# A change to a kernel

A Trainium2 kernel in Tile. Each change is traced through the code before it is run; then its result is given, and at the end why.

## The inputs

From the reference program:

~~~python
D_MODEL = 2048
BATCH = 1
SEQ = 256
DEPTH = 1
CHUNK = 64
D_MIX = D_MODEL
D_MLSTM = D_MIX // 2
MLSTM_HEADS = 4
MLSTM_HEAD_DIM = D_MLSTM // MLSTM_HEADS
D_RGLRU = D_MIX - D_MLSTM
RG_BLOCKS = 8
RG_BLOCK_DIM = D_RGLRU // RG_BLOCKS
CONV_WIDTH = 4
RG_C = 8.0
D_FF = 5632
FFN_WEIGHT = 0.5
ALPHA = float((2 * DEPTH) ** 0.25)
BETA = float((8 * DEPTH) ** -0.25)
LN_EPS = 1e-5
N_SUBLAYERS = 3
IN_COLS = 4 * D_MLSTM + 2 * MLSTM_HEADS + 2 * D_RGLRU
kernel_name = "hybrid_mlstm_rglru_macaron_block"
_drawn_inputs = setup_inputs
def setup_inputs(seed: int = 0) -> dict:
    key = jax.random.key(seed)
    ks = jax.random.split(key, 24)
    nrm = jax.random.normal
    f32 = jnp.float32
    x = nrm(ks[0], (BATCH, SEQ, D_MODEL), f32)
    c = nrm(ks[1], (BATCH, D_MODEL), f32)
    w_ada = nrm(ks[2], (DEPTH, D_MODEL, N_SUBLAYERS * 3 * D_MODEL), f32) * D_MODEL ** -0.5
    b_ada = 0.01 * nrm(ks[3], (DEPTH, N_SUBLAYERS * 3 * D_MODEL), f32)
    ffn1_w13 = nrm(ks[4], (DEPTH, D_MODEL, 2 * D_FF), f32) * D_MODEL ** -0.5
    ffn1_w2 = nrm(ks[5], (DEPTH, D_FF, D_MODEL), f32) * (D_FF ** -0.5 * BETA)
    w_in = nrm(ks[6], (DEPTH, D_MODEL, IN_COLS), f32) * D_MODEL ** -0.5
    f_start = 4 * D_MLSTM + MLSTM_HEADS
    b_in = 0.01 * nrm(ks[7], (DEPTH, IN_COLS), f32)
    b_in = b_in.at[:, f_start:f_start + MLSTM_HEADS].add(
        jnp.linspace(3.0, 6.0, MLSTM_HEADS, dtype=f32))
    mlstm_norm_g = 1.0 + 0.02 * nrm(ks[8], (DEPTH, MLSTM_HEADS, MLSTM_HEAD_DIM), f32)
    rg_conv_w = nrm(ks[9], (DEPTH, CONV_WIDTH, D_RGLRU), f32) * CONV_WIDTH ** -0.5
    rg_conv_b = 0.01 * nrm(ks[10], (DEPTH, D_RGLRU), f32)
    rg_wa = nrm(ks[11], (DEPTH, RG_BLOCKS, RG_BLOCK_DIM, RG_BLOCK_DIM), f32) * RG_BLOCK_DIM ** -0.5
    rg_ba = 0.01 * nrm(ks[12], (DEPTH, D_RGLRU), f32)
    rg_wx = nrm(ks[13], (DEPTH, RG_BLOCKS, RG_BLOCK_DIM, RG_BLOCK_DIM), f32) * RG_BLOCK_DIM ** -0.5
    rg_bx = 0.01 * nrm(ks[14], (DEPTH, D_RGLRU), f32)
    a_pow = jax.random.uniform(ks[15], (DEPTH, D_RGLRU), f32, 0.9, 0.999)
    p = a_pow ** (1.0 / RG_C)
    rg_lambda = jnp.log(p) - jnp.log1p(-p)
    w_out = nrm(ks[16], (DEPTH, D_MIX, D_MODEL), f32) * (D_MIX ** -0.5 * BETA)
    ffn2_w13 = nrm(ks[17], (DEPTH, D_MODEL, 2 * D_FF), f32) * D_MODEL ** -0.5
    ffn2_w2 = nrm(ks[18], (DEPTH, D_FF, D_MODEL), f32) * (D_FF ** -0.5 * BETA)
    ln_g = 1.0 + 0.02 * nrm(ks[19], (DEPTH, N_SUBLAYERS, D_MODEL), f32)
    ln_b = 0.01 * nrm(ks[20], (DEPTH, N_SUBLAYERS, D_MODEL), f32)
    return {"x": x, "c": c, "w_ada": w_ada, "b_ada": b_ada,
            "ffn1_w13": ffn1_w13, "ffn1_w2": ffn1_w2,
            "w_in": w_in, "b_in": b_in, "mlstm_norm_g": mlstm_norm_g,
            "rg_conv_w": rg_conv_w, "rg_conv_b": rg_conv_b,
            "rg_wa": rg_wa, "rg_ba": rg_ba, "rg_wx": rg_wx, "rg_bx": rg_bx,
            "rg_lambda": rg_lambda, "w_out": w_out,
            "ffn2_w13": ffn2_w13, "ffn2_w2": ffn2_w2,
            "ln_g": ln_g, "ln_b": ln_b}
def setup_inputs(seed=0):
    import zlib
    import numpy as np
    out = dict(_drawn_inputs(seed))
    spreads = {}
    factors = {'b_ada': 4.294,
     'mlstm_norm_g': 8.0,
     'rg_conv_b': 8.0,
     'rg_ba': 8.0,
     'rg_bx': 8.0,
     'ln_b': 2.912}
    for name, (base, spread) in spreads.items():
        noise = np.random.default_rng([zlib.crc32(name.encode()), seed]).standard_normal(out[name].shape)
        drawn = base * np.exp(spread * noise) if base else spread * noise
        out[name] = __import__('jax').numpy.asarray(drawn.astype(out[name].dtype))
    for name, factor in factors.items():
        out[name] = (out[name] * factor).astype(out[name].dtype)
    return out
~~~

## The kernel

This version passes the check below. Parts that the changes do not touch are left out, as marked.

~~~python
from contextlib import ExitStack, contextmanager
from functools import partial
from itertools import chain
import numpy as np
import concourse.bass as bass
import concourse.tile as tile
from concourse import mybir
from concourse._compat import with_exitstack
from concourse.masks import make_identity
F32 = mybir.dt.float32
F32R = mybir.dt.float32r
AF = mybir.ActivationFunctionType
ALU = mybir.AluOpType
P = 128
D = 2048
S = 256
KT = D // P
NT = S // P
DFF = 5632
NFF = DFF // P
H = 4
DH = 256
CW = 4
RG_C = 8.0
ALPHA = float(2.0 ** 0.25)
EPS = 1e-5
GRP = 8
STAGES = (2, 3, 4, 7)
RAMP = 32
EARLY = (0, 1, 2)
RAMP_RATE = (0.75, 0.67, 0.88, 0.6)
FFN1_RATE = 0.74
MIX_RATE = dict(o=1.2, x=0.8, g=0.4, v=0.4, k=1.25, q=0.5, heads=0.0, out=1.0)
FFN2_RATE = 0.58
MIXED = (2, 3, 4)
MOD_ACT = (3, 2)
SLOT = 2176
AFF = 1536
NORM_DVE = 1024
@with_exitstack
def block_kernel(ctx: ExitStack, tc: tile.TileContext, a: dict, out: bass.AP):
    nc = tc.nc
    cst = ctx.enter_context(tc.tile_pool(name="cst", bufs=1))
    big = ctx.enter_context(tc.tile_pool(name="big", bufs=1))
    wp = ctx.enter_context(tc.tile_pool(name="wp", bufs=1))
    psp = ctx.enter_context(tc.tile_pool(name="psp", bufs=8, space=bass.MemoryType.PSUM))
    sm = ctx.enter_context(tc.tile_pool(name="sm", bufs=4))
    ph = ctx.enter_context(tc.tile_pool(name="ph", bufs=1))
    dram = ctx.enter_context(tc.tile_pool(name="dram", bufs=1, space=bass.MemoryType.DRAM))
    def slot(name, dtype=F32):
        return ph.tile([P, SLOT], dtype, tag="slot", bufs=6, name=name)
    def spare():
        return [slot(w, F32R)[:, 0:2048] for w in ("sh", "sl")]
    def bank(name):
        return psp.tile([P, 512], F32, tag="ps", name=name)
    def raw_tile(name):
        return wp.tile([P, 2048], F32, tag="raw", bufs=4, name=name)
    credit = [0.0, 0.0]
    fine = [False]
    def load(src, name, into=None):
        tick()
        raw = raw_tile("r" + name)
        nc.sync.dma_start(raw, src)
        return raw, name, into
    def split(tile, act, low):
        raw, name, into = tile
        hi, lo = into() if into else [wp.tile([P, 2048], F32R, tag=w, bufs=3, name=w[0] + name) for w in ("hi", "lo")]
        step = 512 if fine[0] else 2048
        cols = [slice(c, c + step) for c in range(0, 2048, step)]
        for w in cols:
            act.copy(cut(hi, w), like(raw[:, w], hi))
        for w in cols:
            low.tensor_sub(cut(lo, w), like(raw[:, w], lo), cut(hi, w).bitcast(F32))
        return hi, lo
    def load_w(src, name, into=None):
        return split(load(src, name, into), nc.scalar, nc.vector)
    def cut(t, w):
        return t[:, w] if len(t.shape) == 2 else t[:, w.start // P:w.stop // P, :]
    def like(ap, t):
        return ap if len(t.shape) == 2 else ap.rearrange("p (a b) -> p a b", b=P)
    class Pinned:
        def __init__(self, engine):
            self.engine = engine
            self.last = None
        def __getattr__(self, op):
            def issue(*args, **kw):
                self.last = getattr(self.engine, op)(*args, **kw)
                tc.keep_in_program_order(self.last)
                return self.last
            return issue
    V, A, G, T = (Pinned(e) for e in (nc.vector, nc.scalar, nc.gpsimd, nc.tensor))
    marks = []
    @contextmanager
    def marked():
        with ExitStack() as stack:
            for m in marks:
                stack.enter_context(tc.issue_after(m))
            marks.clear()
            yield
    @contextmanager
    def behind():
        with ExitStack() as stack:
            for e in (V, A, G):
                stack.enter_context(tc.issue_after(e.last.ins))
            yield
    ident = cst.tile([P, P], F32, name="ident")
    make_identity(nc, ident)
    mhalf = cst.tile([P, 1], F32, name="mhalf")
    nc.gpsimd.memset(mhalf, -0.5)
    def rows_of(ps, col):
        for k in range(4):
            nc.tensor.transpose(ps[:, k * P:(k + 1) * P], col[:, k:k + 1].to_broadcast([P, P]), ident)
    scb = big.tile([P, D], F32, tag="scb", name="scb")
    sc = cst.tile([P, KT], F32, name="sc")
    nc.scalar.dma_start(sc, a["c"])
    nc.scalar.activation(sc, sc, AF.Silu)
    for n in range(4):
        ps = bank(f"pc{n}")
        rows_of(ps, sc[:, 4 * n:4 * n + 4])
        nc.scalar.copy(scb[:, n * 512:(n + 1) * 512], ps)
    x = big.tile([P, NT, D], F32, tag="x", name="x")
    u2 = big.tile([P, KT, 2, S], F32R, name="u2")
    uh, ul = u2[:, :, 0, :], u2[:, :, 1, :]
    badac = cst.tile([P, 3, 3, KT], F32, name="badac")
    adac = cst.tile([P, 3, 3, KT], F32, name="adac")
    modc = adac[:, :, 0:2, :]
    gate = big.tile([P, D], F32, tag="gate", name="gate")
    todo = list(enumerate(_ada_tiles()))
    def ada_tile(vec=nc.vector, raw=None):
        i, (s, j, kt) = todo.pop(0)
        if raw is None:
            raw = raw_tile(f"ada{i}")
        nc.sync.dma_start(raw, a["w_ada"][i])
        vec.tensor_tensor_reduce(raw, raw, scb, 1.0, badac[:, s, j, kt:kt + 1], ALU.mult, ALU.add,
                                       adac[:, s, j, kt:kt + 1])
    def ada_until(s, j, kt):
        while any(key == (s, j, kt) for _, key in todo):
            ada_tile()
    def tick():
        credit[0] += credit[1]
        while todo and credit[0] >= 1.0:
            credit[0] -= 1.0
            ada_tile()
    def gate_rows(s, weight):
        pt = bank(f"adag{s}")
        nc.tensor.transpose(pt[0:KT, 0:P], adac[:, s, 2, :], ident)
        row = sm.tile([KT, P], F32, tag="grow", bufs=1, name=f"grow{s}")
        nc.scalar.mul(row, pt[0:KT, 0:P], weight)
        line = dram.tile([1, D], F32, name=f"line{s}")
        nc.gpsimd.dma_start(line.rearrange("o (k p) -> (o k) p", p=P), row)
        nc.gpsimd.dma_start(gate, line.to_broadcast([P, D]))
    def rstd_of(var, name):
        v = sm.tile([P, 1], F32, tag="ve", name="ve" + name)
        nc.gpsimd.tensor_scalar_add(v, var, EPS)
        r = sm.tile([P, 1], F32, tag="rs", name="rs" + name)
        nc.gpsimd.tensor_tensor(r, v, mhalf, op=ALU.pow)
        return r
    def stats_of(src, name, vec=nc.vector):
        st = sm.tile([P, 4, 6], F32, tag="st", name="st" + name)
        for n in range(4):
            vec.bn_stats(st[:, n, :], src[:, n * 512:(n + 1) * 512])
        return st
    def aggr(st, name, vec=nc.vector):
        mv = sm.tile([P, 2], F32, tag="mv", name="mv" + name)
        vec.bn_aggr(mv, st.rearrange("p a b -> p (a b)"))
        return mv, rstd_of(mv[:, 1:2], name)
    def moments(st, nm, vec=nc.vector):
        mv, r = aggr(st, nm, vec)
        b = sm.tile([P, 1], F32, tag="nb", name="nb" + nm)
        nc.scalar.mul(b, mv[:, 0:1], -1.0)
        nc.scalar.activation(b, b, AF.Copy, scale=r)
        return mv, r, b
    def normed(st, t, n, nm, on_vector=0):
        mv, r, b = moments(st, nm)
        for k in range(0, D, 512):
            c = slice(k, k + 512)
            if k < on_vector:
                nc.vector.tensor_scalar(n[:, c], x[:, t, c], mv[:, 0:1], r, op0=ALU.subtract, op1=ALU.mult)
            else:
                nc.scalar.activation(n[:, c], x[:, t, c], AF.Identity, bias=b, scale=r)
    def modulate(s, ns, k0, k, act=nc.scalar, vec=nc.vector):
        for kt in range(k0, k0 + k, 2):
            w = min(2, k0 + k - kt)
            ps = bank(f"tu{s}_{kt}")
            for j in range(w):
# ... lines 186 to 188 left out
            u = sm.tile([P, 2, S], F32, tag="u", bufs=2, name=f"u{s}_{kt}")
            for j in range(w):
                act.activation(u[:, j, :], ps[:, j * S:(j + 1) * S], AF.Identity,
                                     bias=modc[:, s, 0, kt + j:kt + j + 1],
                                     scale=modc[:, s, 1, kt + j:kt + j + 1])
            act.copy(uh[:, kt:kt + w, :], u[:, 0:w, :])
            vec.tensor_sub(ul[:, kt:kt + w, :], u[:, 0:w, :], uh[:, kt:kt + w, :].bitcast(F32))
    def ln_rows(s):
        gb = []
        for w in ("ln_g", "ln_b"):
            r = raw_tile(f"{w}{s}")
            nc.sync.dma_start(r, a[w][s:s + 1, :].to_broadcast([P, D]))
            gb.append(r)
        return gb
    def stat_w(ps, hl, w0=0, k0=0, k=KT, first=True, last=True):
        hi, lo = hl
        for j in range(k):
            w = slice(w0 + j * P, w0 + (j + 1) * P)
            st = first and j == 0
            sp = last and j == k - 1
            nc.tensor.matmul(ps, hi[:, w], uh[:, k0 + j, :], start=st, stop=False)
            nc.tensor.matmul(ps, hi[:, w], ul[:, k0 + j, :], start=False, stop=False)
            nc.tensor.matmul(ps, lo[:, w], uh[:, k0 + j, :], start=False, stop=sp)
    def stat_u(ps, hl):
        hi, lo = hl
        ws = [slice(k * P, (k + 1) * P) for k in range(KT)]
        for k, w in enumerate(ws):
            nc.tensor.matmul(ps, hi[:, w], u2[:, k].rearrange("p w b -> p (w b)"), start=k == 0, stop=False)
        for k, w in enumerate(ws):
            nc.tensor.matmul(ps[:, 0:S], lo[:, w], uh[:, k, :], start=False, stop=k == KT - 1)
    def mov_t(ps, hl, acth, actl, k0, t, first, last, te=nc.tensor, part=slice(0, 512)):
        hi, lo = hl
        tk = slice(t * P, (t + 1) * P)
        for j in range(4):
            w = slice(j * 512 + part.start, j * 512 + part.stop)
            o = like(ps[:, part], hi)
            te.matmul(o, acth[:, k0 + j, tk], cut(hi, w), start=first and j == 0, stop=False)
            te.matmul(o, acth[:, k0 + j, tk], cut(lo, w), start=False, stop=False)
            mm = te.matmul(o, actl[:, k0 + j, tk], cut(hi, w), start=False, stop=last and j == 3)
        return mm
    pend = []
    def later(tiles, work):
        pend.append([tiles, work])
    def tile_done(mm):
        for p in pend:
            p[0] -= 1
        while pend and pend[0][0] <= 0:
            with tc.issue_after(mm.ins):
                pend.pop(0)[1]()
    def flush():
        while pend:
            pend.pop(0)[1]()
    def mov_w(pss, hl, acth, actl, k0, first, last):
        for t in range(NT):
            mm = mov_t(pss[t], hl, acth, actl, k0, t, first, last)
        tile_done(mm)
        return mm
    def half(t):
        return lambda: [u[:, :, t * P:(t + 1) * P] for u in (uh, ul)]
    def rows(k):
        return lambda: [u2[:, i:i + 4].rearrange("p a w b -> p (a w b)") for i in (k, k + 4)]
    def residual(s, t, n, y, sts):
        c = slice(n * 512, (n + 1) * 512)
        g = sm.tile([P, 512], F32, tag="gy", bufs=2, name=f"gy{s}{t}{n}")
        nc.vector.tensor_mul(g, y, gate[:, c])
        (nc.gpsimd if sts else nc.vector).tensor_add(x[:, t, c], x[:, t, c], g)
        if sts:
            nc.vector.bn_stats(sts[t][:, n, :], x[:, t, c])
    def scale_x():
        for t in range(NT):
            A.mul(x[:, t, :], x[:, t, :], ALPHA)
    def rstd_in_order(var, nm, sign=1.0):
        v = sm.tile([P, 1], F32, tag="ve", name="ve" + nm)
        G.tensor_scalar(v, var, sign, EPS, op0=ALU.mult, op1=ALU.add)
        r = sm.tile([P, 1], F32, tag="rs", name="rs" + nm)
        G.tensor_tensor(r, v, mhalf, op=ALU.pow)
        return r
    def boundary(s, ps, hls, order, mm, sts, following):
        cs = [slice(c, c + 512) for c in range(0, D, 512)]
        g, b = ln_rows(s)
        if following:
            tiles, nm = following
            fw = {k: load(tiles[k], f"{nm}{k}")[0] for k in (0, 1)}
            sbt = sm.tile([P, 2], F32, tag="sb", bufs=1, name=f"sb{s}")
            sb, sbs = sbt[:, 0:1], sbt[:, 1:2]
        def products(t):
            for n in order[t]:
                if (t, n) not in ps:
                    ps[t, n] = bank(f"tl{s}{t}{n}")
                for args in mm(ps[t, n], t, n):
                    yield args
        def take(t, n, part=slice(0, 512), i=None):
            gy = sm.tile([P, 512], F32, tag="gy", bufs=2, name=f"gy{s}{t}{n}")[:, part]
            c = slice(n * 512 + part.start, n * 512 + part.stop)
            V.tensor_mul(gy, ps[t, n][:, part], gate[:, c])
            yield
            V.tensor_add(x[:, t, c], x[:, t, c], gy)
            yield
            V.bn_stats(sts[t][:, n if i is None else i, :], x[:, t, c])
            yield
        def norm(t):
            mv = sm.tile([P, 2], F32, tag="mv", name=f"mvp{s}{t}")
            V.bn_aggr(mv, sts[t][:, 0:4 + (t and not following), :].rearrange("p a b -> p (a b)"))
            r = rstd_in_order(mv[:, 1:2], f"p{s}{t}")
            sq = sm.tile([P, 2, 4], F32, tag="sq", bufs=2, name=f"sq{s}{t}")
# ... lines 294 to 296 left out
            for n, c in enumerate(cs):
                if following:
                    V.scalar_tensor_tensor(x[:, t, c], x[:, t, c], r, b[:, c], op0=ALU.mult, op1=ALU.add,
                                           accum_out=sq[:, 0, n:n + 1])
                    junk = sm.tile([P, 512], F32, tag="u", bufs=2, name=f"junk{s}{t}{n}")
# ... lines 302 to 307 left out
            if following:
                tot = sm.tile([P, 4], F32, tag="tot", bufs=2, name=f"tot{s}{t}")
# ... lines 310 to 314 left out
                nm_ = sm.tile([P, 2], F32, tag="nb", name=f"nbn{s}{t}")
# ... lines 316 to 319 left out
        def n_of(t, n, k):
            m, r, nb = mrb[t]
            if k < 2:
                V.tensor_scalar(n[:, cs[k]], x[:, t, cs[k]], m, r, op0=ALU.add, op1=ALU.mult)
            else:
                A.activation(n[:, cs[k]], x[:, t, cs[k]], AF.Identity, bias=nb, scale=r)
        def turned(t, n, k):
            pt = bank(f"tu{s}{t}_{k}")
            for j in range(4):
                T.transpose(pt[:, j * P:(j + 1) * P], n[:, (4 * k + j) * P:(4 * k + j + 1) * P], ident)
            return pt
        def u_of(t, pt, k, u=None):
            whole = u is not None
            if not whole:
                u = sm.tile([P, 4, P], F32, tag="u", bufs=2, name=f"u{s}{t}_{k}")
            for j in range(4):
                h, m = (modc[:, s + 1, i, 4 * k + j:4 * k + j + 1] for i in range(2))
                if t and k == 0 and j > 1:
                    V.tensor_scalar(u[:, j, :], pt[:, j * P:(j + 1) * P], m, h, op0=ALU.mult, op1=ALU.add)
                else:
                    A.activation(u[:, j, :], pt[:, j * P:(j + 1) * P], AF.Identity, bias=h, scale=m)
            if not whole:
                split_u(t, u, k)
        def split_u(t, u, k):
            tk = slice(t * P, (t + 1) * P)
            A.copy(uh[:, 4 * k:4 * k + 4, tk], u)
            V.tensor_sub(ul[:, 4 * k:4 * k + 4, tk], u, uh[:, 4 * k:4 * k + 4, tk].bitcast(F32))
        def whole_t(ps, raw, u, k, js=range(4)):
            for j in js:
                T.matmul(ps, u[:, j, :], raw[:, cs[j]], start=k == 0 and j == 0, stop=k == 3 and j == 3)
        def high(k):
            hl[k] = [wp.tile([P, 2048], F32R, tag=w, bufs=3, name=f"{w[0]}{nm}{k}") for w in ("hi", "lo")]
            A.copy(hl[k][0], fw[k])
        def low(k, part=cs):
            for c in part:
                V.tensor_sub(hl[k][1][:, c], fw[k][:, c], hl[k][0][:, c].bitcast(F32))
        def takes(t, ns):
            for n in ns:
                yield from take(t, n)
        def run(steps, m=100):
            for _ in range(m):
                if next(steps, steps) is steps:
                    return
        mrb, pss, hl = {}, [], {}
# ... lines 364 to 452 left out
    def new_stats(s):
        return [sm.tile([P, 5, 6], F32, tag="sts", bufs=2, name=f"sts{s}{t}") for t in range(NT)]
    def ffn(s, w13, w2, start, following=None):
        nonlocal x, gate
        yacc = [slot(f"yacc{t}")[:, 0:D] for t in range(NT)]
        groups = [list(range(g, min(g + GRP, NFF))) for g in range(0, NFF, GRP)]
        hts = {}
        evac = []
        b0 = RAMP // 4 if start else 0
        sts = new_stats(s)
        def new_h(gi):
            hts[gi] = [slot(f"{w}{gi}", F32R)[:, 0:GRP * S].rearrange("p (a b) -> p a b", a=GRP) for w in ("hth", "htl")]
        def rows_block(b, pg=None, first=None):
            i = 8 * (b - b0)
            if pg is None:
                pg = [bank(f"fg{s}{b}{t}") for t in range(NT)]
                for k in range(4):
                    mov_w(pg, load_w(w13[i + k], f"fg{s}_{b}{k}"), uh, ul, k * 4, k == 0, k == 3)
            pv = [bank(f"fv{s}{b}{t}") for t in range(NT)]
            for k in range(4):
                if first and k == 0:
                    tile = first
                else:
                    tile = load(w13[i + 4 + k], f"fv{s}_{b}{k}")
                    with marked():
                        tile = split(tile, nc.scalar, nc.vector)
                mov_w(pv, tile, uh, ul, k * 4, k == 0, k == 3)
            if 4 * b // GRP not in hts:
                new_h(4 * b // GRP)
            gated(b, pg, pv)
        def gated(b, g, v, fresh=None):
            sg = []
            for t in range(NT):
                w = sm.tile([P, 512], F32, tag="u", bufs=2, name=f"sg{s}{b}{t}")
                nc.scalar.activation(w, g[t], AF.Silu)
                nc.vector.tensor_mul(w, w, v[t])
                sg.append(w)
            later(2, lambda: turn(b, sg, fresh))
        def turn(b, sg, fresh=None):
            if fresh is not None:
                new_h(fresh)
            hth, htl = hts[4 * b // GRP]
            i = 4 * b % GRP
            for t in range(NT):
# ... lines 497 to 500 left out
                ps = ps.rearrange("p (a b) -> p a b", a=4)
                nc.scalar.copy(hth[:, i:i + 4, tk], ps)
                nc.vector.tensor_sub(htl[:, i:i + 4, tk], ps, hth[:, i:i + 4, tk].bitcast(F32))
        units = RAMP // 2
        blocks = RAMP // 4
        room, sgs = {}, {}
        def rooms():
            extra = [slot(f"extra{i}")[:, 0:D] for i in range(2)]
            homes = [None, extra[0], extra[1], yacc[0], gate, yacc[1], x[:, 0, :], x[:, 1, :]]
            for b in range(1, blocks):
                q4 = [homes[b][:, 512 * i:512 * (i + 1)] for i in range(4)]
                room[2 * b], room[2 * b + 1] = q4[0:2], q4[2:4]
            return homes[2:4]
        def ramp(ns):
# ... lines 515 to 518 left out
            for st, k in enumerate(STAGES):
                credit[:] = 0.0, RAMP_RATE[st]
                first, last = st == 0, st == len(STAGES) - 1
                if last:
                    new_h(0)
                held = {}
                hls, ahead = ahead, {}
                def tile_of(i):
                    nonlocal n_w
                    if i not in hls:
                        hls[i] = load_w(a["w13_r"][n_w], f"ra{n_w}")
                        n_w += 1
                    return hls[i]
                def banks(q):
                    if q < 2:
                        if first:
                            kept[q] = [bank(f"kp{q}{t}") for t in range(NT)]
                        return kept[q]
                    return [bank(f"rp{st}_{q}{t}") for t in range(NT)]
                def products(q, pss, j0, nj):
                    a0, a1 = j0 == 0, j0 + nj == k
                    if q in kept:
                        a0, a1 = a0 and first, a1 and last
                    for j in range(j0, j0 + nj):
                        tile_of((q * k + j) // 4)
                    for t in range(NT):
                        tk = slice(t * P, (t + 1) * P)
                        for j in range(j0, j0 + nj):
                            hi, lo = tile_of((q * k + j) // 4)
                            w = slice((q * k + j) % 4 * 512, (q * k + j) % 4 * 512 + 512)
                            nc.tensor.matmul(pss[t], uh[:, k0 + j, tk], hi[:, w], start=a0 and j == j0, stop=False)
                            nc.tensor.matmul(pss[t], uh[:, k0 + j, tk], lo[:, w], start=False, stop=False)
                            mm = nc.tensor.matmul(pss[t], ul[:, k0 + j, tk], hi[:, w], start=False,
                                                  stop=a1 and j == j0 + nj - 1)
                    return mm
                if first:
# ... lines 555 to 567 left out
                for q in range(units):
                    if q == units - 2 and not last:
                        k1 = k0 + k
                        for i in range((q * k) // 4, units * k // 4):
# ... lines 572 to 576 left out
                    if q in held:
                        pss = held[q]
                        mm = products(q, pss, 1, k - 1)
                    else:
                        pss = banks(q)
                        mm = products(q, pss, 0, k)
                    tile_done(mm)
                    if q not in kept:
                        for ps, p in zip(pss, room[q]):
                            if first:
                                nc.scalar.copy(p, ps)
                            else:
                                nc.vector.tensor_add(p, p, ps)
                    if last and q % 2:
                        b = q // 2
                        g, v = (kept.get(i) or room[i] for i in (q - 1, q))
                        if b == 2:
                            gated(b, g, v, fresh=1)
                        elif b < 4:
                            gated(b, g, v)
                        else:
                            sgs[b] = room[9] if b == 5 else g
                            for t in range(NT):
                                nc.scalar.activation(sgs[b][t], g[t], AF.Silu)
                                nc.vector.tensor_mul(sgs[b][t], sgs[b][t], v[t])
                k0 += k
        def g1(gi):
            grp = groups[gi]
            if start and gi in (2, 3):
                new_h(gi)
                b = 2 * gi
                later(1, lambda: turn(b, sgs[b]))
                later(3, lambda: turn(b + 1, sgs[b + 1]))
                if gi == 3:
                    later(3, fetch)
                return
            for b in range(grp[0] // 4, grp[-1] // 4 + 1):
                if b or start:
                    rows_block(b)
        def fetch():
            with tc.issue_after(evac[-1].ins):
                nc.scalar.dma_start(bq, a["b_s"])
                nc.scalar.dma_start(rgp, a["rgp"])
            for t in range(NT):
                nc.scalar.dma_start(x[:, t, :], a["x"][t * P:(t + 1) * P, :])
            scale_x()
        def g2(gi):
            grp = groups[gi]
            hth, htl = hts[gi]
            nk = len(grp) // 4
            for n in range(4):
                c = slice(n * 512, (n + 1) * 512)
# ... lines 629 to 632 left out
                          k == 0, k == nk - 1)
                for t in range(NT):
                    if gi == 0:
                        evac.append(nc.scalar.copy(yacc[t][:, c], pss[t]))
                    else:
                        nc.vector.tensor_add(yacc[t][:, c], yacc[t][:, c], pss[t])
        def w2_tile(gi, n, k, pss):
            hth, htl = hts[gi]
            kg = 2 * gi + k
            if k == 0:
                pss[n] = [bank(f"py{gi}_{n}_{t}") for t in range(NT)]
            mov_w(pss[n], load_w(w2[kg * 4 + n], f"w2{s}_{kg}_{n}"), hth, htl, k * 4, k == 0, k == 1)
            if k:
                c = slice(n * 512, (n + 1) * 512)
                for t in range(NT):
                    nc.vector.tensor_add(yacc[t][:, c], yacc[t][:, c], pss[n][t])
        parts = []
        def token_sums():
            home = big.tile([P, 2, KT, P], F32R, tag="x", name="sums")
            ah = raw_tile("usum").rearrange("p (k b) -> p k b", k=8)
            nc.vector.tensor_add(ah, uh[:, 0:8, :].bitcast(F32), ul[:, 0:8, :].bitcast(F32))
            a11, a12, a21, a22 = (ah[:, k:k + 4, t * P:(t + 1) * P] for t in range(NT) for k in (0, 4))
            ss = raw_tile("ssum").rearrange("p (k b) -> p k b", k=KT)
            s1, s2, s3, s4 = (ss[:, 4 * i:4 * i + 4, :] for i in range(4))
            nc.vector.tensor_add(s1, a21, a22)
            nc.vector.tensor_sub(s2, s1, a11)
            nc.vector.tensor_sub(s3, a11, a21)
            nc.vector.tensor_sub(s4, a12, s2)
            sh, sl = home[:, 0], home[:, 1]
            nc.scalar.copy(sh, ss)
            nc.vector.tensor_sub(sl, ss, sh.bitcast(F32))
            parts[:] = sh, sl
        held = {}
        def fetch_w(b, j):
            tag = {0: "scb", 1: "gate"}.get(j)
            nm = f"b{b}_{j}"
            t = big.tile([P, 2048], F32, tag=tag, name=nm) if tag else raw_tile(nm)
            nc.sync.dma_start(t, w13[8 * b + (0, 4, 1, 5)[j]])
            held[b, j] = t
        def mixed(b, ws, more):
            sh, sl = parts
            r = [held.pop((b, j)) for j in range(4)]
            def parted(j, nm):
                return split((r[j], f"{nm}{s}_{b}", None), nc.scalar, nc.vector)
            def product(ps, hl, acth, actl, k0, t, first, last):
                tile_done(mov_t(ps, hl, acth, actl, k0, t, first, last))
            def plain(pss, k, at, first, last):
                tile_k = load_w(w13[8 * b + at + k], f"f{s}_{b}{at}{k}")
                for t in range(NT):
                    mm = mov_t(pss[t], tile_k, uh, ul, 4 * k, t, first[t], last[t])
                tile_done(mm)
            def part_bank(nm):
                return bank(f"{nm}{s}_{b}")
            def half_tile(tag, nm):
                return sm.tile([P, 512], F32, tag=tag, bufs=2, name=f"{nm}{s}{b}")
            sub = nc.vector.tensor_sub
            add = nc.vector.tensor_add
            p1 = part_bank("m1")
            product(p1, parted(0, "q1"), uh, ul, 0, 0, True, True)
            next(ws)()
            g = [part_bank("fg0"), part_bank("fg1")]
            v = [part_bank("fv0"), None]
            product(g[0], parted(2, "q2"), uh, ul, 4, 0, True, False)
            plain(g, 2, 0, (False, True), (False, False))
            product(v[0], parted(3, "q3"), sh, sl, 12, 0, True, False)
            sub(r[0], r[1], r[0])
            sub(r[1], r[3], r[1])
            sub(r[3], r[3], r[0])
            w0 = half_tile("u", "wa")
            nc.scalar.copy(w0, p1)
            next(ws)()
            p6 = part_bank("m6")
            product(p6, parted(3, "q6"), sh, sl, 4, 0, True, True)
            z0 = half_tile("gy", "za")
            add(z0, w0, p6)
            plain(g, 3, 0, (False, False), (True, False))
            sub(r[2], r[2], r[3])
            if more:
                fetch_w(b + 1, 3)
            p7 = part_bank("m7")
            product(p7, parted(1, "q7"), sh, sl, 8, 0, True, True)
            z1 = half_tile("gy", "zb")
            add(z1, z0, p7)
            next(ws)()
            if more:
                fetch_w(b + 1, 1)
            p5 = part_bank("m5")
            product(p5, parted(0, "q5"), sh, sl, 0, 0, True, True)
            add(z0, z0, p5)
            add(w0, w0, g[0])
            nc.scalar.activation(w0, w0, AF.Silu)
            next(ws)()
            if more:
                fetch_w(b + 1, 0)
            product(g[1], parted(2, "q4"), uh, ul, 4, 1, False, True)
            w1 = half_tile("u", "wb")
            add(w1, z1, g[1])
            nc.scalar.activation(w1, w1, AF.Silu)
            add(z1, z1, p5)
            v[1] = part_bank("fv1")
            plain(v, 2, 4, (False, True), (False, False))
            if more:
                fetch_w(b + 1, 2)
            plain(v, 3, 4, (False, False), (True, True))
            for t, (w, z) in enumerate(((w0, z0), (w1, z1))):
                add(z, z, v[t])
                nc.vector.tensor_mul(w, w, z)
            if 4 * b // GRP not in hts:
                new_h(4 * b // GRP)
            later(3, lambda: turn(b, [w0, w1]))
        ps_last = {}
        behind_t = []
        def g2_kept(gi):
            hth, htl = hts[gi]
            for n in range(4):
                for t in range(NT):
                    ps_last[t, n] = bank(f"tl{s}{t}{n}")
            for k, n in ((0, 0), (1, 0), (0, 1), (1, 1), (0, 2), (0, 3), (1, 2), (1, 3)):
                hl = load_w(w2[(2 * gi + k) * 4 + n], f"w2{s}_{2 * gi + k}_{n}")
                if k and n > 1:
                    mov_t(ps_last[0, n], hl, hth, htl, k * 4, 0, False, False)
                    behind_t.append((n, hl))
                else:
                    mov_w([ps_last[t, n] for t in range(NT)], hl, hth, htl, k * 4, k == 0, False)
        done = 0
        if start is not None:
            ramp(start)
            credit[:] = 0.0, FFN1_RATE
            done = 2
            g2(0)
            flush()
        else:
            pg, first = nxt.pop()
            credit[:] = -4.0, FFN2_RATE
            rows_block(0, pg, first)
            xd = dram.tile([P, NT * D], F32, name="xd")
            nc.sync.dma_start(xd, x.rearrange("p t d -> p (t d)"))
        for gi in range(done, len(groups)):
            if not start and gi in MIXED:
                pss = {}
                ws = iter([partial(w2_tile, gi - 1, n, k, pss) for n in range(4) for k in range(2)])
                if gi == MIXED[0]:
                    ada_until(s, 2, KT - 1)
                    for j in (0, 2, 3, 1):
                        fetch_w(2 * gi, j)
                for b in (2 * gi, 2 * gi + 1):
                    mixed(b, ws, b < 2 * MIXED[-1] + 1)
                if gi == MIXED[-1]:
                    x = big.tile([P, NT, D], F32, tag="x", name="xb")
                    gate = big.tile([P, D], F32, tag="gate", name="gateb")
                    gate_rows(s, 0.5)
                    nc.sync.dma_start(x.rearrange("p t d -> p (t d)"), xd)
                    scale_x()
                    for t in range(NT):
                        for n in range(4):
                            residual(s, t, n, yacc[t][:, n * 512:(n + 1) * 512], None)
                continue
            g1(gi)
            if not start and gi == MIXED[0] - 1:
                token_sums()
            if gi == len(groups) - 2:
                ada_until(s, 2, KT - 1)
                gate_rows(s, 0.5)
            if gi == len(groups) - 1:
                g2_kept(gi - 1)
            elif gi:
                g2(gi - 1)
                if gi == len(groups) - 2:
                    for t in range(NT):
                        for n in range(4):
                            residual(s, t, n, yacc[t][:, n * 512:(n + 1) * 512], None)
        if following:
            ada_until(s + 1, 1, KT - 1)
        hth, htl = hts[len(groups) - 1]
        credit[:] = 0.0, 0.0
        fine[0] = True
        hls = [load_w(w2[(NFF // 4 - 1) * 4 + n], f"w2{s}l{n}", (spare, half(0), half(1), None)[n]) for n in range(4)]
        hth0, htl0 = hts[len(groups) - 2]
        def last_tile(ps, t, n):
            if t:
                for m, hl in behind_t:
                    yield ps_last[1, m], hl, hth0, htl0, 4, 1, False, False
                behind_t.clear()
            yield ps, hls[n], hth, htl, 0, t, False, True
        boundary(s, ps_last, hls, ((0, 1, 2, 3), (3, 0, 1, 2)), last_tile, sts, following)
    def log1p_exp_neg(dst, src, z, q):
        nc.vector.scalar_tensor_tensor(z, src, -1.0, src, op0=ALU.mult, op1=ALU.max)
        nc.scalar.activation(z, z, AF.Exp, scale=-1.0)
        nc.vector.tensor_scalar_add(q, z, 2.0)
        nc.vector.reciprocal(q, q)
        nc.vector.tensor_mul(z, z, q)
        nc.vector.tensor_mul(q, z, z)
        nc.vector.tensor_scalar_mul(dst, q, 1.0 / 17)
        for k in (15, 13, 11, 9, 7, 5, 3):
            nc.vector.scalar_tensor_tensor(dst, dst, 1.0 / k, q, op0=ALU.add, op1=ALU.mult)
        nc.vector.scalar_tensor_tensor(dst, dst, 1.0, z, op0=ALU.add, op1=ALU.mult)
        nc.vector.tensor_scalar_mul(dst, dst, 2.0)
    bq = cst.tile([P, 33], F32, name="bq")
    rgp = cst.tile([P, 8, 8], F32, name="rgp")
    spt = cst.tile([P, 5, 8], F32, name="spt")
    sp8, nsp8 = spt[:, 0, :], spt[:, 1, :]
    def softplus_lambda():
        lam = rgp[:, 7, :]
        log1p_exp_neg(sp8, lam, spt[:, 2, :], spt[:, 3, :])
        nc.vector.tensor_scalar(spt[:, 4, :], lam, -1.0, 0.0, op0=ALU.mult, op1=ALU.max)
        nc.vector.tensor_add(sp8, sp8, spt[:, 4, :])
        nc.vector.tensor_scalar_mul(sp8, sp8, RG_C)
        nc.vector.tensor_scalar_mul(nsp8, sp8, -1.0)
    def mixer(following):
        s = 1
        def v8(tile):
            return tile[:, 0:8 * S].rearrange("p (a b) -> p a b", a=8)
        def causal():
            nc.gpsimd.memset(msk, 0.0)
            nc.gpsimd.affine_select(out=msk, in_=msk, compare_op=ALU.is_ge, fill=-1e30, base=0,
                                    pattern=[[1, S]], channel_multiplier=-1)
        def proj(i0, n, dst, after=None):
            for i in range(n):
                ps = bank(f"pj{i0 + i}")
                stat_u(ps, load_w(a["w_s"][i0 + i], f"s{i0 + i}"))
                nc.scalar.activation(dst[:, i, -S:], ps[:, 0:S], AF.Identity, bias=bq[:, i0 + i:i0 + i + 1])
                nc.vector.tensor_add(dst[:, i, -S:], dst[:, i, -S:], ps[:, S:])
                if after and i in after:
                    after[i]()
        def brow(src, c, name):
            r = sm.tile([P, 512], F32, tag="gy", bufs=2, name=name)
            nc.scalar.dma_start(r, src[:, c].to_broadcast([P, 512]))
            return r
        for n in range(2):
            c = slice(n * 512, (n + 1) * 512)
            w = [a["w_vo"][8 + n * 4 + k] for k in range(4)]
            if n == 0:
                pss, first = nxt.pop()
                credit[:] = -4.0, MIX_RATE['o']
                og = slot("og")[:, 0:2048].rearrange("p (t d) -> p t d", t=NT)
            else:
                pss = [bank(f"po{n}{t}") for t in range(NT)]
                for k in range(4):
                    if k == 0:
                        tile = first
                    else:
                        tile = load(w[k], f"o{n}{k}")
                        with marked():
# ... lines 876 to 895 left out
        gcol = sm.tile([P, 48], F32, tag="gcol", bufs=1, name="gcol")[:, 0:8]
        emc = sm.tile([P, 8], F32, tag="emc", bufs=1, name="emc")
        def gates():
            nc.scalar.activation(ig, pif[0:4, :S], AF.Identity, bias=bq[0:4, 0:1])
            nc.scalar.activation(fg, pif[32:36, :S], AF.Identity, bias=bq[32:36, 0:1])
            log1p_exp_neg(lf, fg, z4, q4)
            nc.vector.scalar_tensor_tensor(lf, fg, 0.0, lf, op0=ALU.min, op1=ALU.subtract)
            nc.vector.tensor_tensor_scan(fc, ones, lf, 0.0, op0=ALU.mult, op1=ALU.add)
            nc.vector.tensor_sub(gs, ig, fc)
            nc.vector.tensor_tensor_scan(mx, ones, gs, 0.0, op0=ALU.mult, op1=ALU.max)
            nc.vector.tensor_scalar_mul(nmx, mx, -1.0)
            nc.vector.tensor_add(mt, fc, mx)
        def gate_cols():
            pcol = bank("pcol")
            for t in range(NT):
                T.transpose(pcol[:, t * 4:t * 4 + 4], gs[:, t * P:(t + 1) * P], ident[0:4, 0:4])
                T.transpose(pcol[:, 8 + t * 4:12 + t * 4], mt[:, t * P:(t + 1) * P], ident[0:4, 0:4])
            nc.vector.tensor_copy(gcol, pcol[:, 0:8])
            nc.scalar.activation(emc, pcol[:, 8:16], AF.Exp, scale=-1.0)
# ... lines 915 to 918 left out
        def conv():
            for n in range(8):
                nc.scalar.activation(xc[:, n, :], xr[:, n, 0:S], AF.Identity, bias=rgp[:, 4, n:n + 1],
                                     scale=rgp[:, 0, n:n + 1])
                for tap in range(1, CW):
                    nc.vector.scalar_tensor_tensor(xc[:, n, :], xr[:, n, tap:tap + S], rgp[:, tap, n:n + 1],
                                                   xc[:, n, :], op0=ALU.mult, op1=ALU.add)
        def rg_gates():
            wax = raw_tile("wax").rearrange("p (a b) -> p a b", a=16)
            nc.sync.dma_start(wax, a["wax"])
            for n in range(8):
                pr = bank(f"pr{n}")
                nc.tensor.matmul(pr[:, 0:S], wax[:, n, :], xc[:, n, :], start=True, stop=True)
                nc.tensor.matmul(pr[:, S:], wax[:, 8 + n, :], xc[:, n, :], start=True, stop=True)
                nc.scalar.activation(rr[:, n, :], pr[:, 0:S], AF.Sigmoid, bias=rgp[:, 5, n:n + 1])
                nc.scalar.activation(ii[:, n, :], pr[:, S:], AF.Sigmoid, bias=rgp[:, 6, n:n + 1])
        def recurrence():
            for n in range(0, 8, 2):
# ... lines 937 to 941 left out
                sq = sm.tile([P, 2, S], F32, tag="u", bufs=2, name=f"sq{n}")
# ... lines 943 to 949 left out
        def rg_out():
            for n in range(0, 8, 2):
                b = slice(n, n + 2)
                t2 = sm.tile([P, 2, S], F32, tag="u", bufs=2, name=f"t2{n}")
                nc.scalar.activation(t2, gg[:, b, :], AF.Square, scale=float(np.sqrt(0.044715)))
                nc.vector.scalar_tensor_tensor(t2, t2, 1.0, gg[:, b, :], op0=ALU.add, op1=ALU.mult)
                nc.scalar.activation(t2, t2, AF.Tanh, scale=float(np.sqrt(2.0 / np.pi)))
                nc.vector.scalar_tensor_tensor(t2, t2, 1.0, gg[:, b, :], op0=ALU.add, op1=ALU.mult)
                nc.vector.scalar_tensor_tensor(t2, t2, 0.5, hr[:, b, :], op0=ALU.mult, op1=ALU.mult)
                nc.scalar.copy(rh[:, b, :], t2)
                nc.vector.tensor_sub(rl[:, b, :], t2, rh[:, b, :].bitcast(F32))
        nc.gpsimd.memset(xr[:, :, 0:3], 0.0)
        credit[1] = MIX_RATE['x']
        proj(1, 8, xr, {1: gates})
        scale_x()
        causal()
        conv()
        credit[1] = MIX_RATE['g']
        proj(9, 8, gg, {3: rg_gates, 5: lambda: (gate_cols(), recurrence())})
        rh, rl = v8(slot("rh", F32R)), v8(slot("rl", F32R))
        rg_out()
        ada_until(1, 2, KT - 1)
        gate_rows(1, 1.0)
        credit[1] = MIX_RATE['v']
        v = slot("v")[:, 0:NT * H * (DH + 1)].rearrange("p (t h d) -> p t h d", t=NT, h=H)
        for n in range(2):
# ... lines 976 to 986 left out
        credit[1] = MIX_RATE['k']
# ... lines 988 to 1004 left out
        def head_out(h, dw):
            for t in range(NT):
# ... lines 1007 to 1011 left out
                rd = sm.tile([P, 1], F32, tag="rd", name="rd" + nm)
# ... lines 1013 to 1016 left out
                st = sm.tile([P, 6], F32, tag="hst", name="hst" + nm)
                nc.vector.bn_stats(st, pn[:, 0:DH])
                mv = sm.tile([P, 2], F32, tag="hmv", name="hmv" + nm)
                nc.vector.bn_aggr(mv, st)
                ve = sm.tile([P, 1], F32, tag="hve", name="hve" + nm)
# ... lines 1022 to 1027 left out
        def head_split(h):
            pt = bank(f"pt{h}")
            for j in range(2):
                for t in range(NT):
                    nc.tensor.transpose(pt[:, j * S + t * P:j * S + (t + 1) * P],
                                        og[:, t, h * DH + j * P:h * DH + (j + 1) * P], ident)
            pt = pt.rearrange("p (a b) -> p a b", a=2)
            dh = uh[:, 2 * h:2 * h + 2, :]
            nc.scalar.copy(dh, pt)
            nc.vector.tensor_sub(ul[:, 2 * h:2 * h + 2, :], pt, dh.bitcast(F32))
        sts = new_stats(s)
        pss = {}
        def out_tile(n, k, first, last):
            if first:
                pss[n] = [bank(f"pw{n}{t}") for t in range(NT)]
            ah, al = (uh, ul) if k < 2 else (rh, rl)
            mm = mov_w(pss[n], load_w(a["w_out"][k * 4 + n], f"wo{n}{k}"), ah, al, k % 2 * 4, first, last)
            if last:
                for t in range(NT):
                    residual(s, t, n, pss[n][t], sts)
            return mm
        dws = {}
        credit[1] = MIX_RATE['q']
        for h in range(H):
            qt_ = sm.tile([P, 2, S], F32, tag="u", bufs=2, name=f"qt{h}")
# ... lines 1053 to 1058 left out
        credit[1] = MIX_RATE['heads']
# ... lines 1060 to 1071 left out
        credit[1] = MIX_RATE['out']
# ... lines 1073 to 1088 left out
        def last(ps, t, n):
            if n == 2:
                for k in (0, 1):
                    yield ps, behind_t[k], uh, ul, k * 4, 1, False, k == 1
                return
            for i, k in enumerate(order[t]):
                ah, al = (uh, ul) if k < 2 else (rh, rl)
                yield ps, hls[k], ah, al, k % 2 * 4, t, i == 0, i == 3
# ... lines 1097 to 1107 left out
        def norm(c):
            for t in range(NT):
                mv, r, b = mom[t]
                nc.scalar.activation(n0[t][:, c], x[:, t, c], AF.Identity, bias=b, scale=r)
# ... lines 1112 to 1118 left out
def _ada_tiles():
    out = [(0, j, kt) for kt in range(KT) for j in range(2)] + [(0, 2, kt) for kt in range(KT)]
    out += [(1, j, kt) for kt in range(KT) for j in range(2)] + [(1, 2, kt) for kt in range(KT)]
    out += [(2, j, kt) for kt in range(KT) for j in range(2)] + [(2, 2, kt) for kt in range(KT)]
    return out
def _cols(w):
    k, n = w.shape
    return np.ascontiguousarray(w.reshape(k // P, P, n // P, P).transpose(2, 1, 0, 3)).reshape(n // P, P, k)
def _rows(w):
    k, n = w.shape
    return np.ascontiguousarray(w.reshape(k // 512, 4, P, n // 512, 512).transpose(0, 3, 2, 1, 4)).reshape(
        k // 512, n // 512, P, 2048)
def _chan(v):
    return np.ascontiguousarray(v.reshape(-1, P).T)
# ... lines 1133 to 1174 left out
def kernel(**inputs):
    import concourse.bacc as _bacc
    from concourse.bass_utils import run_bass_kernel_spmd as _run
    arrays = {f"in_{k}": v for k, v in _layout(**{k: np.asarray(v) for k, v in inputs.items()}).items()}
    nc = _bacc.Bacc("TRN2", target_bir_lowering=False, num_devices=1)
    aps = {k[3:]: nc.dram_tensor(k, v.shape, mybir.dt.from_np(v.dtype), kind="ExternalInput").ap()
           for k, v in arrays.items()}
    o = nc.dram_tensor("out_dram", (S, D), F32, kind="ExternalOutput").ap()
    with tile.TileContext(nc, schedule_with_timeline_sim=True) as tc:
        block_kernel(tc, aps, o)
    r = _run(nc, [arrays], core_ids=[0])
    return np.asarray(r.results[0]["out_dram"]).reshape(1, S, D)
~~~

## The check

Each version is built for the chip and then run in the instruction-level simulator with its race detector on. The run must end, and the outputs must be finite and agree with the reference within bounds. A version can fail by a data race, a semaphore race, a deadlock, NaN or inf, wrong values, a read of memory that it has not written, or a refusal by the build. The simulator fills memory that was never written with NaN and refuses most reads of bytes that still belong to an earlier tile. Tile gives a tile its slot at its first write; tiles of one tag take their slots in the order in which the code first writes them, while other ready work may be reordered; a deadlock over slots is found when the kernel is built.

## Change 1, to the kernel above

~~~diff
--- before.py
+++ after.py
@@ -29,10 +29,10 @@
 RAMP = 32
 EARLY = (0, 1, 2)
 RAMP_RATE = (0.75, 0.67, 0.88, 0.6)
-FFN1_RATE = 0.74
-MIX_RATE = dict(o=1.2, x=0.8, g=0.4, v=0.4, k=1.25, q=0.5, heads=0.0, out=1.0)
-FFN2_RATE = 0.58
-MIXED = (2, 3, 4)
+FFN1_RATE = 0.84
+MIX_RATE = dict(o=1.2, x=0.8, g=0.6, v=0.5, k=1.25, q=0.5, heads=0.0, out=1.3)
+FFN2_RATE = 0.4
+MIXED = {2: 4, 3: 4, 4: 4, 5: 4, 6: 4, 7: 4, 8: 3, 9: 3, 10: 2}
 MOD_ACT = (3, 2)
 SLOT = 2176
 AFF = 1536
@@ -670,6 +670,10 @@
             nc.sync.dma_start(t, w13[8 * b + (0, 4, 1, 5)[j]])
             held[b, j] = t
         def mixed(b, ws, more):
+            fill = iter((0, 1, 1, 1) if MIXED[b] == 3 else (0, 1, 0, 1) if MIXED[b] == 2 else (1, 1, 1, 1))
+            def filler():
+                if next(fill):
+                    next(ws)()
             sh, sl = parts
             r = [held.pop((b, j)) for j in range(4)]
             def parted(j, nm):
@@ -689,7 +693,7 @@
             add = nc.vector.tensor_add
             p1 = part_bank("m1")
             product(p1, parted(0, "q1"), uh, ul, 0, 0, True, True)
-            next(ws)()
+            filler()
             g = [part_bank("fg0"), part_bank("fg1")]
             v = [part_bank("fv0"), None]
             product(g[0], parted(2, "q2"), uh, ul, 4, 0, True, False)
@@ -700,7 +704,7 @@
             sub(r[3], r[3], r[0])
             w0 = half_tile("u", "wa")
             nc.scalar.copy(w0, p1)
-            next(ws)()
+            filler()
             p6 = part_bank("m6")
             product(p6, parted(3, "q6"), sh, sl, 4, 0, True, True)
             z0 = half_tile("gy", "za")
@@ -713,7 +717,7 @@
             product(p7, parted(1, "q7"), sh, sl, 8, 0, True, True)
             z1 = half_tile("gy", "zb")
             add(z1, z0, p7)
-            next(ws)()
+            filler()
             if more:
                 fetch_w(b + 1, 1)
             p5 = part_bank("m5")
@@ -721,7 +725,7 @@
             add(z0, z0, p5)
             add(w0, w0, g[0])
             nc.scalar.activation(w0, w0, AF.Silu)
-            next(ws)()
+            filler()
             if more:
                 fetch_w(b + 1, 0)
             product(g[1], parted(2, "q4"), uh, ul, 4, 1, False, True)
@@ -767,28 +771,33 @@
             rows_block(0, pg, first)
             xd = dram.tile([P, NT * D], F32, name="xd")
             nc.sync.dma_start(xd, x.rearrange("p t d -> p (t d)"))
+        ws = iter(())
+        def grp_at(gi):
+            return groups[gi][0] // 4, groups[gi][-1] // 4
         for gi in range(done, len(groups)):
-            if not start and gi in MIXED:
+            if not start and 2 * gi in MIXED:
                 pss = {}
-                ws = iter([partial(w2_tile, gi - 1, n, k, pss) for n in range(4) for k in range(2)])
-                if gi == MIXED[0]:
+                if gi < len(groups) - 1:
+                    ws = chain(ws, [partial(w2_tile, gi - 1, n, k, pss) for n in range(4) for k in range(2)])
+                if 2 * gi == min(MIXED):
                     ada_until(s, 2, KT - 1)
                     for j in (0, 2, 3, 1):
                         fetch_w(2 * gi, j)
-                for b in (2 * gi, 2 * gi + 1):
-                    mixed(b, ws, b < 2 * MIXED[-1] + 1)
-                if gi == MIXED[-1]:
+                for b in range(grp_at(gi)[0], grp_at(gi)[1] + 1):
+                    mixed(b, ws, b + 1 in MIXED)
+                if gi == len(groups) - 1:
                     x = big.tile([P, NT, D], F32, tag="x", name="xb")
                     gate = big.tile([P, D], F32, tag="gate", name="gateb")
                     gate_rows(s, 0.5)
                     nc.sync.dma_start(x.rearrange("p t d -> p (t d)"), xd)
                     scale_x()
                     for t in range(NT):
-                        for n in range(4):
-                            residual(s, t, n, yacc[t][:, n * 512:(n + 1) * 512], None)
+                        nc.vector.tensor_mul(yacc[t], yacc[t], gate)
+                        nc.vector.tensor_add(x[:, t, :], x[:, t, :], yacc[t])
+                    g2_kept(gi - 1)
                 continue
             g1(gi)
-            if not start and gi == MIXED[0] - 1:
+            if not start and 2 * gi + 2 == min(MIXED):
                 token_sums()
             if gi == len(groups) - 2:
                 ada_until(s, 2, KT - 1)
~~~

### Trace

1. The diff, hunk by hunk.
- Constants: `FFN1_RATE`, `MIX_RATE` and `FFN2_RATE` change the pace of `ada_tile` (tag "raw"). `MIXED` becomes a map from block 2..10 to a filler count.
- `mixed` gains `fill` and `filler`, which decide whether `next(ws)()` runs.
- Three hunks replace the four `next(ws)()` calls with `filler()`. They touch `w2_tile`, the banks `py*` of tag "ps", `yacc` and `hts`.
- Main loop: `ws` is chained across groups, groups 1..5 go through `mixed`, and `token_sums` moves to gi = 0. The `x` and `gate` reload, a whole-row residual on `yacc` and `g2_kept(4)` move to gi = 5. Tags touched include "slot", "x", "gate", "scb", "ps" and "raw".

2. Loop shape for the second FFN (`start` is None). NFF = 44 and GRP = 8 give groups 0..4 of 8 and group 5 = 40..43. `grp_at` gives (2,3), (4,5), (6,7), (8,9), (10,10) for gi = 1..5. `2 * gi in MIXED` holds for gi = 1..5. At gi = 0, `g1(0)` runs `rows_block(1)`, then `2 * 0 + 2 == min(MIXED)` runs `token_sums`. `more` is true up to b = 9 and false at b = 10. The largest weight index is `w13[8 * 10 + 7]` = 87 of 88 tiles. The first FFN has `start` set and skips the branch.

3. Does `ws` run dry or keep items? Supply: gi = 1..4 chain 8 items each, 32 items for w2 groups 0..3. Demand: six blocks of 4, then 3 + 3 + 2, which is 32. They match. Group 3's items fall as follows. Block 8 takes (n0,k0), (n0,k1), (n1,k0). Block 9 takes (n1,k1), (n2,k0), (n2,k1). Block 10 takes (n3,k0), (n3,k1). Each `partial` holds its own `pss` object, so rebinding `pss = {}` at gi = 5 leaves group 3's dictionary intact. Group 4 goes through `g2_kept(4)` and group 5 through `boundary`, so all 11 row groups of w2 are used once.

4. Is `hts[gi-1]` written before `w2_tile` reads it? `later(3, turn)` fires after three `tile_done` calls. In block 4, the q1 product is one, filler (n0,k0) two and the q2 product three, so `turn(3)` is traced before the second filler, the k = 1 tile that reads rows 4..7. For group 0, `turn(1)` has `later(2)` and fires after block 2's first filler, whose k = 0 tile reads rows 0..3 from `turn(0)`. `turn(9)` fires at `plain(g, 2, ...)` in block 10. `turn(10)` fires after the third `mov_w` of `g2_kept`, before `boundary` reads `hts[5]`. This order holds.

5. Slot tag, 6 slots: `yacc` takes 2 and each `hts` group takes 2. `hts[5]` is first written in `turn(10)`, while `hts[4]` is live for `g2_kept`. It needs the slots of `hts[3]`, whose last reader is block 10's fourth filler, traced earlier. At most two `hts` groups are live at once, and the count is 6.

6. PSUM, 8 banks, with banks now held across a block edge. `pss[1]` of group 3 holds 2 banks from block 8's last filler to block 9's first active filler. In block 9 before that filler: 2 held, `m1`, `turn(8)`'s two banks (lines left out in `turn`), `fg0`, `fg1`, `fv0`. `m1` is freed by `nc.scalar.copy(w0, p1)`, so this stays within 8. In block 10, `pss[3]` is held from the second to the fourth filler beside g0, g1, v0, with `m6` and `m7` passing through and `m5` taken after the third filler: 2 + 3 + at most 3. `g2_kept` fills its 8 banks two at a time. `turn(10)` asks for a bank when 6 are written, and the transposes free on their own copies. No cycle follows from these printed lines.

7. Tags "x", "gate", "scb". `token_sums` takes tag "x" after the `xd` store, which is traced before the loop. `xb` is first written by the reload after block 10's last read of `sh, sl`. `gateb` follows `r[1]` of block 10, and `more` is false there, so nothing else takes "gate". `scb` is given up at `fetch_w(2, 0)`, after `ada_until(s, 2, KT - 1)` empties `todo`; (2,2,15) is its last key. The new rates only move ada tiles, and `ada_until` guards each printed use.

8. Who first writes the second FFN's `yacc`? `ffn` allocates fresh tiles per call: `yacc = [slot(f"yacc{t}")[:, 0:D] ...]`. Before the residual at gi = 5, the printed writers are:
- `g2`, with `if gi == 0: evac.append(nc.scalar.copy(yacc[t][:, c], pss[t]))`;
- the ramp's `room`, only with `start`;
- `w2_tile`, whose only evacuation is `nc.vector.tensor_add(yacc[t][:, c], yacc[t][:, c], pss[n][t])`, which has no `gi == 0` case.

Before the change, `MIXED` began at group 2. gi = 1 took the plain path, and `elif gi: g2(gi - 1)` ran `g2(0)`, whose copy filled all four column blocks of both `yacc` tiles before any `w2_tile` add.

9. After the change, in the second FFN. At gi = 0, `gi == len(groups) - 1` is false and `elif gi` is false, so `g2` is not called. gi = 1..5 enter the mixed branch and end with `continue`, so `g2` is never called at all. The `g2(0)` above the loop sits under `if start is not None`. The first access to `yacc0` is then block 2's second filler, `w2_tile(0, 0, 1)`: `tensor_add(yacc[0][:, 0:512], yacc[0][:, 0:512], pss[0][0])`. It reads 128 × 2048 bytes that this tile never wrote. The omitted lines 629 to 632 lie inside `g2`, which does not run. The omitted `turn` lines sit between `hts` setup and a PSUM copy; the printed `turn` never names `yacc`.

10. What do those bytes hold? The "slot" tag has 6 slots and is used all through the first FFN and the mixer (`yacc`, `extra`, `hth`, `htl`, `sh`, `sl`, `og`, `rh`, `rl`, `v`). The add gives `yacc0` its slot as its first write, and its input reads columns 0..511, which still belong to an earlier tile. The simulator refuses such a read, and this comes on every schedule.

11. Remaining new instructions. `tensor_mul(yacc[t], yacc[t], gate)` and `tensor_add(x[:, t, :], x[:, t, :], yacc[t])` are fp32 SBUF operands of [128, 2048] starting at partition 0 on VectorE, both legal. They follow the last group 3 add of block 10 and `scale_x` through data dependencies. They come long after step 9's read.

12. Weighing. Item counts, `hts` order, slot counts and bank counts close in steps 3 to 7; a slot deadlock at build remains possible only through omitted lines. The missing first copy of `yacc` is certain: the add in `w2_tile(0, 0, 1)` reads a slot holding an earlier tile's data. NaN or wrong values would follow only if that read were let through. The forecast is a refused read of another tile's bytes in block 2 of the second FFN.

Verdict before the run: it reads memory that it has not written, or goes out of bounds (chance of passing: 2 in 100).

### Result

The version read memory that it had not written, or went out of bounds.

~~~text
RuntimeError: Attempt to read data for sbuf tensor yacc0_8562 (id: 978) accessed memory that's potentially conflicting with
  - fg2_8281 (line 51, id: 936)
~~~

## Trying a fix

Steps 8 to 10 found this fault: `yacc0_8562` (id 978) is read by the add in `w2_tile`, and its slot still holds bytes of `fg2_8281` (id 936, line 51, `slot`). The repair must supply group 0's first write; `w2_tile` is its only evacuation.

~~~diff
--- before.py
+++ after.py
@@ -646,5 +646,8 @@
                 c = slice(n * 512, (n + 1) * 512)
                 for t in range(NT):
-                    nc.vector.tensor_add(yacc[t][:, c], yacc[t][:, c], pss[n][t])
+                    if gi == 0:
+                        nc.vector.tensor_copy(yacc[t][:, c], pss[n][t])
+                    else:
+                        nc.vector.tensor_add(yacc[t][:, c], yacc[t][:, c], pss[n][t])
         parts = []
         def token_sums():
~~~

For group 0, each of the four column blocks of both `yacc` tiles is copied once at k = 1, after both products have accumulated in the bank; groups 1 to 3 then add. The copy stays on VectorE and adds no tile, slot or bank. The remaining risk is a fault the refusal hid: a bank or slot order across left-out lines, or values in the longer mixed range. The printed counts close, so passing is likely. Chance of passing: 88 in 100.

The patched version passed the check.

The run confirms that a plain first write for group 0 clears the refusal and that no further fault shows in the simulator; the patched version was not run on a chip. The patch cures the fault: the copy replaces one add per column block and token tile, so it adds no order and gives up no part of the change. The printed code shows no other place to mend.

## Why change 1 failed

An accumulator needs a plain first write. The rule comes from the code, and the checker's refusal of bytes that still belong to an earlier tile reports its breach. Before the change the `gi == 0` copy in `g2(0)` supplied that write ahead of every add in `w2_tile`. A chip would be harmed too, as the code shows: stale slot contents would be summed into `yacc` and reach `x` through the residual (not run).

The trace in hindsight. The forecast was right, and steps 8 and 9 decided it. Step 1 is false in "Three hunks replace the four `next(ws)()` calls": four hunks do, one call each. It is also false that `g2_kept(4)` moves to gi = 5: the passing kernel already ran it at gi = 5 on the plain path, and only its call site changes. Step 6 is false in "`turn(10)` asks for a bank when 6 are written": after the third `mov_w` of `g2_kept` only the four banks of `n` 0 and 1 are written, which leaves more room, not less. Step 6 also rested on the left-out lines of `turn` for its bank count, and step 10 could not name the earlier owner. The failing run reached the simulator, which settles the doubt in step 12 about a slot deadlock at build. The patched version passed, in line with the item, slot and order counts of steps 3 to 5.

To carry over. When a change reroutes loop iterations to another code path, find which path held an accumulator's first plain write (here the `gi == 0` copy) and check that it, or another plain write in its place, still runs before the first read-modify-write add.
